# A change to a kernel

A Trainium2 kernel in raw Bass. Each change is traced through the code before it is run; then its result is given, and at the end why.

## The inputs

From the reference program:

~~~python
D_MODEL = 2048
BATCH = 1
SEQ = 512
DEPTH = 1
D_MIX = D_MODEL
SSM_WIDTH = D_MIX // 2
SSM_GROUP = 16
SSM_GROUPS = SSM_WIDTH // SSM_GROUP
SSM_STATE = 64
SSM_CHUNK = 128
DIFF_WIDTH = D_MIX // 4
DIFF_HEADS = 4
DIFF_HEAD_DIM = DIFF_WIDTH // (2 * DIFF_HEADS)
DIFF_V_DIM = 2 * DIFF_HEAD_DIM
XATTN_WIDTH = D_MIX - SSM_WIDTH - DIFF_WIDTH
XATTN_HEADS = 4
XATTN_HEAD_DIM = XATTN_WIDTH // XATTN_HEADS
MEM_TOKENS = 256
ROPE_THETA = 10000.0
Q_BLOCK = 128
NORM_EPS = 1e-6
MASK_VALUE = -1e30
_first_inputs = first_inputs
_narrow_inputs = first_inputs
CHUNK = 64
MIX_WIDTH = D_MODEL
CONV_WIDTH = MIX_WIDTH // 2
CONV_GROUPS = 16
CONV_K = 3
GLA_WIDTH = MIX_WIDTH - CONV_WIDTH
GLA_HEADS = 4
GLA_DK = GLA_WIDTH // 2
GLA_HEAD_K = GLA_DK // GLA_HEADS
GLA_HEAD_V = GLA_WIDTH // GLA_HEADS
GLA_RANK = 16
GLA_TAU = 16.0
EPS = 1e-6
SPLIT_SIZES = (CONV_WIDTH, CONV_WIDTH, CONV_WIDTH, CONV_WIDTH,
               GLA_DK, GLA_DK, GLA_WIDTH, GLA_WIDTH, GLA_RANK)
N_KV = 4
def setup_inputs(seed=0):
    out = dict(first_inputs(seed))
    for name, value in second_inputs(seed + 1).items():
        if name != "x":
            out[name + "_2"] = value
    for name, value in third_inputs(seed + 2).items():
        if name != "x":
            out[name + "_3"] = value
    return out
def setup_inputs(seed=0):
    import zlib
    import numpy as np
    out = dict(_drawn_inputs(seed))
    spreads = {}
    factors = {'norm_g_2': 8.0,
     'conv_b_2': 8.0,
     'gla_w_up_2': 8.0,
     'gla_b_gate_2': 64.0,
     'gla_norm_g_2': 49.886}
    for name, (base, spread) in spreads.items():
        noise = np.random.default_rng([zlib.crc32(name.encode()), seed]).standard_normal(out[name].shape)
        drawn = base * np.exp(spread * noise) if base else spread * noise
        out[name] = __import__('jax').numpy.asarray(drawn.astype(out[name].dtype))
    for name, factor in factors.items():
        out[name] = (out[name] * factor).astype(out[name].dtype)
    return out
~~~

## The kernel

This version passes the check below. Parts that the changes do not touch are left out, as marked.

~~~python
import concourse.bass as bass
from concourse import mybir
from contextlib import ExitStack
import math
F32 = mybir.dt.float32
F32R = mybir.dt.float32r
I32 = mybir.dt.int32
ALU = mybir.AluOpType
ACT = mybir.ActivationFunctionType
AX = mybir.AxisListType
P = 128
SEQ = 512
D = 2048
KT = D // P
TT = SEQ // P
NC = 512
# ... lines 17 to 41 left out
def wo_columns(st):
    if st[0] == "wor":
        return slice(D - 256, D)
    return slice(st[2] * NC, min((st[2] + 1) * NC, D - 256))
# ... lines 46 to 58 left out
        before = self.freed[b]
# ... lines 60 to 64 left out
        b, _, before, _ = self.at[stage, key]
# ... lines 66 to 75 left out
        b, _, _, after = self.at[stage, key]
        return self.free[b], after
    def half_released(self, stage, key=0):
        b, _, _, after = self.at[stage, key]
# ... lines 80 to 109 left out
def block1(K):
    nc, T, ps, bk = K.nc, K.T, K.ps, K.bk
    hT, yT, X = K.A_kt, K.B_kt, K.X
# ... lines 113 to 184 left out
    mix, gain_post, junk = w("mix", TT, D), w("gain_post", D), w("junk", 4, NC)
    U_d = nc.dram_tensor("u_blocks", (P, S_G, S_B), F32).ap()
    KD = nc.dram_tensor("taps", (S_H, S_G, 2 * P), F32).ap()
    CA_d = nc.dram_tensor("out_matrices", (S_C, P, S_CG * P), F32).ap()
    Y_d = nc.dram_tensor("y_channels", (S_G, S_H, S_L, S_B), F32).ap()
# ... lines 190 to 206 left out
    K.paired_tiles[1] = ut[0:2]
# ... lines 208 to 212 left out
    K.tiles[mt[0]]["after"] += [(("m_turn", tt), k4) for tt in range(2) for k4 in range(KT // 4)]
# ... lines 214 to 231 left out
    K.mids[qt[0][1]], K.mids[qt[0][2]] = [("rope", 0, 0)], [("rope", 0, 1)]
# ... lines 233 to 258 left out
        K.mids[tq] = [("vturn", h)] + attention_steps(n)
        script += [tq] + attention_steps(n + 1)
        K.mids[tk] = [("rope", h + 1, 0), p2.pop(0)]
        script += [tk] + attention_steps(n + 2)
        K.mids[tv] = [("rope", h + 1, 1), p2.pop(0)]
        script += [tv] + attention_steps(n + 3)
        n += 4
    K.mids[xt[0]] = [("vturn", DF_H - 1)] + attention_steps(n)
    script += [xt[0], p2.pop(0)] + attention_steps(n + 1)
    K.mids[xt[1]] = attention_steps(n + 2)
# ... lines 269 to 273 left out
        K.mids[t_] = attention_steps(n) if n < len(units) + 3 else []
# ... lines 275 to 281 left out
    K.mids[gs[7]] = K.mids[gs[7]] + [("ych_parts", 0)]
    K.wo_order[1] = [4, 5, 6, 7, 0, 1, 2, 3]
# ... lines 284 to 311 left out
    s_pre, s_par, s_tab = K.sem("norm_pre_loaded"), K.sem("b1_params"), K.sem("b1_tables")
    s_mem = K.sem("mem_loaded")
    K.s_mem = s_mem
# ... lines 315 to 339 left out
    def pool_params(pool):
        n = 0
        vec_of = lambda ap: ap.rearrange("o (k p) -> p (o k)", p=P)
        with nc.allow_non_contiguous_dma(reason="small per-channel parameters"):
# ... lines 344 to 350 left out
            for dst, src in ((norm_mem, vec_of(T["norm_mem"])), (b_glu, vec_of(T["b_glu"])),
                             (subln, T["diff_subln"].rearrange("o d -> d o")), (invf, T["c_invf"]), (sgn, T["c_sgn"]),
                             (d_skip[0:S_H, :], T["ssm_d"][0].rearrange("g h -> h g"))):
                pool.dma_start(dst, src).then_inc(s_par, 16)
                n += 16
        K.par_count[1] = n
# ... lines 357 to 439 left out
    def pool_wo(pool, st):
        if st[2] == 0:
            pool.wait_ge(K.y_done, K.y_base[1] + KT)
# ... lines 443 to 593 left out
    def act_tile(act, L, st):
        _, _, name, i = st
        b = ps(st)
        if name == "glu":
            if i >= 2:
                act.wait_ge(K.y_done, K.y_base[1] + 8 + i - 1)
# ... lines 600 to 627 left out
        elif name == "gd":
            ins = nc.scalar.activation(yT[:, 8 + i, :], b, ACT.Silu)
        elif name == "gx":
            ins = nc.scalar.activation(yT[:, 12 + i, :], b, ACT.Silu)
        elif name == "gs":
            ins = nc.scalar.activation(yT[:, i, :], b, ACT.Silu)
# ... lines 634 to 692 left out
        L(nc.scalar.activation(pc_re, pc_re, ACT.Copy, scale=sgn[:, 1:2]))
        L(nc.scalar.activation(pc_im, pc_im, ACT.Copy, scale=-1.0))
# ... lines 695 to 780 left out
    K.act_wo_row[1] = K.act_row_square[1] = act_wo_row
# ... lines 782 to 821 left out
    def vec_m_turn(vec, L, st):
        tt = st[1]
        if tt == 0:
            vec.wait_ge(s_par, K.par_count[1])
# ... lines 826 to 851 left out
    def vec_ss_3(vec, L, st):
# ... lines 853 to 857 left out
        vec.wait_ge(s_par, K.par_count[1])
# ... lines 859 to 920 left out
    def vec_rope_tab(vec, L, st):
        vec.wait_ge(s_tab, 48)
        vec.wait_ge(s_par, K.par_count[1])
# ... lines 924 to 1040 left out
    def vec_tile(vec, L, st):
        _, _, name, i = st
        if name == "glu":
# ... lines 1044 to 1047 left out
            y = yT[:, i, :].rearrange("p (b j) -> p j b", j=S_L)
            nc.vector.tensor_tensor(y, y, s_.rearrange("p (j b) -> p j b", b=S_B), ALU.mult).then_inc(K.y_done, 1)
# ... lines 1050 to 1113 left out
    def vec_at_o(vec, L, st):
# ... lines 1115 to 1117 left out
        y = yT[:, 8 + i, :]
# ... lines 1119 to 1125 left out
        vec.sem_inc(K.y_done, 1)
# ... lines 1127 to 1133 left out
    K.vec_wo_row[1] = vec_wo_row
# ... lines 1135 to 1142 left out
    K.y_base[1] = K.y_count
    K.y_count += KT
    K.mix_parts[1] = (K.A_parts.rearrange("p (k t) -> p k t", t=SEQ), K.B_parts.rearrange("p (k t) -> p k t", t=SEQ))
    K.sq_junk[1], K.wo_releases[1] = junk, 2
    K.wo_src[1] = (T["w_out"][0], yT)
    K.params[1] = pool_params
    def mix_wait(act, g):
        if g == 4:
            act.wait_ge(*bk.filled(gs[7]))
        act.wait_ge(K.y_done, K.y_base[1] + (8 if g >= 4 else 8 + 2 * g + 2))
    K.mix_wait[1] = mix_wait
# ... lines 1154 to 1175 left out
GLA_NC = SEQ // GLA_CH
GLA_TAU = 16.0
def block2(K):
    nc, T, ps, bk = K.nc, K.T, K.ps, K.bk
    yT, X = K.A_kt, K.X
    h_hi = K.B_parts.rearrange("p (k t) -> p k t", t=SEQ)
    h_lo = K.X_parts.rearrange("p t (k c) -> p t k c", c=P)
    x_keep = nc.dram_tensor("x_keep_2", (SEQ, D), F32).ap()
    s_keep = [K.sem(f"x_rows{tt}_kept_2") for tt in range(TT)]
    s_back = K.sem("x_back_2")
    h_whole = K.X.rearrange("p t (k c) -> p t k c", c=P)
    def norm_parts(k4, tt):
        four = slice(4 * k4, 4 * k4 + 4)
        return h_hi[:, four, tt * P:(tt + 1) * P], h_whole[:, tt, four, :], h_lo[:, tt, four, :]
    def norm_gain_wait(act, tt):
        act.wait_ge(s_par, K.par_count[2])
        act.wait_ge(s_keep[tt], 16)
    K.norm_parts[2], K.norm_gain_wait[2] = norm_parts, norm_gain_wait
    a = K.arena()
    v = a("b2_v", 2, TT, GLA_VD)
    r = a("b2_r", 2, 2, NC)
    ab = a("b2_ab", NC)
    gd = a("b2_gd", NC)
    q = a("b2_q", 2, NC)
    k = a("b2_k", 2, NC)
    mn = a("b2_mn", NC)
    bcum = a("b2_bcum", NC)
    dec = a("b2_dec", GLA_NC)
    kd = a("b2_kd", NC)
    kn = a("b2_kn", TT, P)
    state = a("b2_state", GLA_NC, GLA_VD)
    sq = a("b2_sq", 2, NC)
    rs = a("b2_rs", NC)
    w_up = a("w_up", C2_DK)
    assert a.at[0] <= WORK - (ADA_SLOTS + 1) * ADA_W
    a = K.arena()
    tmp_h = a("b2_ch", 2, NC)
    tmp_u = a("b2_u", 2, NC + 2)
    tmp_y = a("b2_y", 2, NC)
    tmp_z = a("b2_z", 2, NC)
    fg = K.work[:, 2 * D:3 * D]
    prm = K.keep(16 + 24 + 8 + 4 + 8)
    norm_g, conv_w, conv_b = prm[:, 0:16], prm[:, 16:40], prm[:, 40:48]
    b_gate, gla_g = prm[:, 48:52], prm[:, 52:60]
    K.norm_gain[2] = (norm_g, None)
    col, c0 = {}, 0
    for n, w in (("ch", 1024), ("cb", 1024), ("cc", 1024), ("cz", 1024),
                 ("gq", 512), ("gk", 512), ("gv", 1024), ("gr", 1024), ("gd", 16)):
        col[n] = c0
        c0 += w
    def tile(name, i, mode="T", w=P):
        st = ("tile", 2, name, i)
        K.tile(st, [(T["w_in_2"][0], col[name] + i * w, w)], mode, w, h_hi, SEQ, lo=h_lo)
        return st
    script = [("norm", 2, tt) for tt in range(TT)]
    script.append(tile("gd", 0, w=16))
    K.tiles[script[-1]]["beside"] = 16
    K.after_norm(script[-1], 2)
    K.paired_tiles[2] = [script[-1], ("tile", 2, "gk", 0)]
    heads = []
    for h in range(GLA_H):
        heads.append([tile("gk", h), tile("gq", h), tile("gv", h, "N", GLA_VD),
                      tile("gr", 2 * h), tile("gr", 2 * h + 1)])
    convs = [[tile(n, i) for n in ("ch", "cc", "cb", "cz")] for i in range(8)]
    for h in range(GLA_H):
        t = heads[h]
        script += [t[0], ("gla_gate", h), t[1], ("gla_kt", h), t[2], ("gla_u", h), t[3], ("gla_o", h), t[4],
                   ("gla_ss", h)]
    for c in convs:
        script += c
    script += [("wo", 2, n) for n in range(4)]
    script += [("final", 2, tt) for tt in range(TT)]
    for st in script:
        if st[0] == "gla_gate":
            K.uses[st] = [("x", "S", 2)]
        elif st[0] == "gla_kt":
            K.uses[st] = [("t", "S", 1)]
        elif st[0] == "gla_u":
            K.uses[st] = [((half, par), "S", 1) for half in range(2) for par in range(2)]
        elif st[0] == "gla_o":
# ... lines 1256 to 1261 stand in the diff
    s_kd = K.sem("gla_kd_ready")
    s_state = K.sem("gla_state_ready")
    s_sq = K.sem("gla_squares_ready")
    s_act = K.sem("gla_act_ready")
    s_vec = K.sem("gla_vec_ready")
    s_conv = K.sem("conv_vec_done")
    def pool_params(pool):
        n = 0
        with nc.allow_non_contiguous_dma(reason="small per-channel parameters"):
            for dst, src in ((norm_g, T["norm_g_2"].rearrange("o (k p) -> p (o k)", p=P)),
                             (conv_b, T["conv_b_2"].rearrange("o (k p) -> p (o k)", p=P)),
                             (b_gate, T["gla_b_gate_2"].rearrange("o (k p) -> p (o k)", p=P)),
                             (gla_g, T["gla_norm_g_2"].rearrange("o h (j p) -> p (o h j)", p=P)),
                             (conv_w[:, 0:8], T["conv_w_2"][0, 0:1].rearrange("o (k p) -> p (o k)", p=P)),
                             (conv_w[:, 8:16], T["conv_w_2"][0, 1:2].rearrange("o (k p) -> p (o k)", p=P)),
                             (conv_w[:, 16:24], T["conv_w_2"][0, 2:3].rearrange("o (k p) -> p (o k)", p=P))):
                pool.dma_start(dst, src).then_inc(s_par, 16)
                n += 16
        K.par_count[2] = n
    def pool_norm(pool, st):
        _, _, tt = st
        g = K.blocks.index(2)
        if tt == 0:
            if g > 0:
                pool.wait_ge(K.y_done, K.y_base[1] + KT)
            pool.dma_start(w_up[0:16, :], T["gla_w_up_2"][0]).then_inc(s_up, 16)
            pool.dma_start(w_up[16:32, :], T["gla_w_up_2"][0]).then_inc(s_up, 16)
            pool.dma_start(K.reset[:, :], T["c_reset"].partition_broadcast(P)).then_inc(s_up, 16)
        if g == 0:
            pool.wait_ge(K.s_x[tt], 16)
        else:
            pool.wait_ge(K.x_done, (g - 1) * TT + tt + 1)
        pool.dma_start(x_keep[tt * P:(tt + 1) * P, :], X[:, tt, :]).then_inc(s_keep[tt], 16)
# ... lines 1295 to 1300 stand in the diff
    def pe_gate(pe, st):
        h = st[1]
        pe.wait_ge(*bk.released(("tile", 2, "gd", 0)))
        if h == 0:
            pe.wait_ge(s_up, 48)
        bk.take(pe, st, "x")
        nc.tensor.matmul(ps(st, "x"), lhsT=w_up[0:32, h * P:(h + 1) * P], rhs=gd[0:32, :], start=True,
                         stop=True).then_inc(bk.full_sem(st, "x"), 1)
    def pe_kt(pe, st):
        h = st[1]
        pe.wait_ge(s_kd, h + 1)
        bk.take(pe, st, "t")
        for tt in range(TT):
            mm = nc.tensor.transpose(ps(st, "t")[:, tt * P:(tt + 1) * P], kd[:, tt * P:(tt + 1) * P], K.ident[:, :])
        mm.then_inc(bk.full_sem(st, "t"), 1)
    def pe_u(pe, st):
        h = st[1]
        pe.wait_ge(*bk.released(("gla_kt", h), "t"))
        for half in range(2):
            pe.wait_ge(*bk.released(("tile", 2, "gv", h), half))
        for half in range(2):
            for par in range(2):
                bk.take(pe, st, (half, par))
                for j in range(2):
                    tt = 2 * half + j
                    rows = slice(par * GLA_CH, (par + 1) * GLA_CH)
                    mm = nc.tensor.matmul(ps(st, (half, par))[:, j * GLA_VD:(j + 1) * GLA_VD], lhsT=kn[rows, tt, :],
                                          rhs=v[rows, h % 2, tt, :], start=True, stop=True)
                mm.then_inc(bk.full_sem(st, (half, par)), 1)
    def pe_o(pe, st):
        h = st[1]
        pe.wait_ge(s_state, h + 1)
        pe.wait_ge(*bk.released(("tile", 2, "gq", h)))
        for vt in range(2):
            bk.take(pe, st, vt)
            for c in range(GLA_NC):
                mm = nc.tensor.matmul(ps(st, vt)[:, c * GLA_CH:(c + 1) * GLA_CH],
                                      lhsT=state[:, c, vt * P:(vt + 1) * P],
                                      rhs=q[:, h % 2, c * GLA_CH:(c + 1) * GLA_CH], start=True, stop=True)
            mm.then_inc(bk.full_sem(st, vt), 1)
    def pe_ss(pe, st):
        h = st[1]
        pe.wait_ge(s_sq, 2 * h + 2)
        bk.take(pe, st, "s")
        for vt in range(2):
            mm = nc.tensor.matmul(ps(st, "s"), lhsT=K.ones[:, :], rhs=sq[:, vt, :], start=(vt == 0), stop=(vt == 1))
        mm.then_inc(bk.full_sem(st, "s"), 1)
    def act_tile(act, L, st):
        _, _, name, i = st
        b = ps(st)
        if name in ("gd", "gq", "gk", "gv", "gr", "ch", "cz"):
            act.wait_ge(*bk.filled(st))
        if name == "gd":
            ins = nc.scalar.activation(gd[0:32, :], b[0:32, :], ACT.Copy)
        elif name == "gq":
            if i >= 2:
                act.wait_ge(*bk.filled(("gla_o", i - 2), 1))
            ins = nc.scalar.activation(q[:, i % 2, :], b, ACT.Copy, scale=GLA_K ** -0.5)
        elif name == "gk":
            if i >= 2:
                act.wait_ge(s_kd, i - 1)
            ins = nc.scalar.activation(k[:, i % 2, :], b, ACT.Copy)
        elif name == "gv":
            if i >= 2:
                act.wait_ge(*bk.filled(("gla_u", i - 2), (1, 1)))
            for half in range(2):
                act.wait_ge(*bk.filled(st, half))
                nc.scalar.activation(v[:, i % 2, 2 * half:2 * half + 2, :], ps(st, half).rearrange("p (t n) -> p t n", n=GLA_VD),
                                     ACT.Copy).then_inc(bk.free_sem(st, half), 1)
            return
        elif name == "gr":
            h, j = i // 2, i % 2
            if h >= 2:
                act.wait_ge(K.y_done, K.y_base[2] + 2 * (h - 2) + 2)
            ins = nc.scalar.activation(r[:, h % 2, j, :], b, ACT.Silu)
        elif name == "ch":
            if i >= 2:
                act.wait_ge(s_conv, 2 * (i - 2) + 1)
            else:
                act.wait_ge(K.y_done, K.y_base[2] + 8)
# ... lines 1381 to 1388 left out
    def act_gate(act, L, st):
        h = st[1]
        if h == 0:
            act.wait_ge(s_par, K.par_count[2])
# ... lines 1393 to 1407 left out
    def act_o(act, L, st):
        h = st[1]
        for vt in range(2):
            act.wait_ge(*bk.filled(st, vt))
            if h >= 1 and vt == 0:
                act.wait_ge(*bk.filled(("gla_ss", h - 1), "s"))
                act.wait_ge(K.y_done, K.y_base[2] + 2 * h)
# ... lines 1415 to 1417 left out
    def act_ss(act, L, st):
        h = st[1]
        act.wait_ge(*bk.filled(st, "s"))
        if h >= 1:
            act.wait_ge(K.y_done, K.y_base[2] + 2 * h)
# ... lines 1423 to 1426 left out
    def vec_tile(vec, L, st):
        _, _, name, i = st
        b = ps(st)
        if name == "cc":
            vec.wait_ge(*bk.filled(st))
            vec.wait_ge(*bk.released(("tile", 2, "ch", i)))
            if i == 0:
                L(nc.vector.memset(tmp_u[:, :, 0:2], 0.0))
                vec.wait_ge(s_par, K.par_count[2])
            u, y = tmp_u[:, i % 2, :], tmp_y[:, i % 2, :]
            nc.vector.tensor_tensor(u[:, 2:NC + 2], b, tmp_h[:, i % 2, :], ALU.mult).then_inc(bk.free_sem(st), 1)
            vec.wait_ge(*bk.released(st))
            L.settle()
            nc.vector.tensor_scalar(y, u[:, 0:NC], conv_w[:, i:i + 1], conv_b[:, i:i + 1], ALU.mult, ALU.add).then_inc(s_conv, 1)
            vec.wait_ge(s_conv, 2 * i + 1)
            for j in (1, 2):
                L(nc.vector.scalar_tensor_tensor(y, u[:, j:NC + j], conv_w[:, 8 * j + i:8 * j + i + 1], y, ALU.mult, ALU.add))
# ... lines 1444 to 1449 left out
        elif name == "cz":
            vec.wait_ge(*bk.released(st))
            y = tmp_y[:, i % 2, :]
            nc.vector.tensor_tensor(yT[:, i, :], y, tmp_z[:, i % 2, :], ALU.mult).then_inc(K.y_done, 1)
            vec.wait_ge(K.y_done, K.y_base[2] + 8 + i + 1)
            vec.sem_inc(s_conv, 1)
    def vec_gate(vec, L, st):
        h = st[1]
        if h == 0:
            vec.wait_ge(s_par, K.par_count[2])
        vec.wait_ge(*bk.half_released(st, "x"))
        L(nc.vector.tensor_scalar(mn[:, :], ps(st, "x"), b_gate[:, h:h + 1], 0.0, ALU.add, ALU.min))
        L.settle()
        vec.sem_inc(bk.free_sem(st, "x"), 1)
        vec.wait_ge(s_act, 4 * h + 1)
        L(nc.vector.tensor_tensor(mn[:, :], mn[:, :], ab[:, :], ALU.subtract))
        L.settle()
        L(nc.vector.tensor_tensor_scan(bcum[:, :], K.reset[:, :], mn[:, :], 0.0, ALU.mult, ALU.add))
        L.settle()
        b3 = bcum.rearrange("p (c l) -> p c l", l=GLA_CH)
        nc.vector.tensor_tensor(mn.rearrange("p (c l) -> p c l", l=GLA_CH),
                                b3[:, :, GLA_CH - 1:GLA_CH].to_broadcast([P, GLA_NC, GLA_CH]), b3,
                                ALU.subtract).then_inc(s_vec, 1)
        vec.wait_ge(s_act, 4 * h + 3)
        vec.wait_ge(*bk.released(("tile", 2, "gk", h)))
        if h >= 1:
            vec.wait_ge(*bk.filled(("gla_kt", h - 1), "t"))
        nc.vector.tensor_tensor(kd[:, :], k[:, h % 2, :], mn[:, :], ALU.mult).then_inc(s_kd, 1)
        vec.wait_ge(s_kd, h + 1)
    def vec_u(vec, L, st):
        h = st[1]
        if h >= 1:
            vec.wait_ge(*bk.filled(("gla_o", h - 1), 1))
        for c in range(GLA_NC):
            tt, par = c // 2, c % 2
            key, j = (tt // 2, par), tt % 2
            u = ps(st, key)[:, j * GLA_VD:(j + 1) * GLA_VD]
            if j == 0:
                vec.wait_ge(*bk.filled(st, key))
            if c == 0:
                L(nc.vector.tensor_copy(state[:, 0, :], u))
            else:
                ins = nc.vector.scalar_tensor_tensor(state[:, c, :], state[:, c - 1, :], dec[:, c:c + 1], u, ALU.mult, ALU.add)
                L(ins)
            L.settle()
            if j == 1:
                vec.sem_inc(bk.free_sem(st, key), 1)
        vec.sem_inc(s_state, 1)
    def vec_ss(vec, L, st):
        h = st[1]
        vec.wait_ge(s_act, 4 * h + 4)
        L(nc.vector.reciprocal(rs[:, :], rs[:, :]))
        L.settle()
        for vt in range(2):
            o = ps(("gla_o", h), vt)
            nc.vector.tensor_tensor(sq[:, vt, :], o, rs[:, :], ALU.mult).then_inc(bk.free_sem(("gla_o", h), vt), 1)
            vec.wait_ge(*bk.released(("gla_o", h), vt))
            vec.wait_ge(*bk.released(("tile", 2, "gr", 2 * h + vt)))
            nc.vector.scalar_tensor_tensor(yT[:, 8 + 2 * h + vt, :], sq[:, vt, :], gla_g[:, 2 * h + vt:2 * h + vt + 1],
                                           r[:, h % 2, vt, :], ALU.mult, ALU.mult).then_inc(K.y_done, 1)
    def vec_wo_row(vec, L, st, tt):
        c = wo_columns(st)
        if st[0:3] == ("wo", 2, 0) and tt == 0:
            vec.wait_ge(s_back, 16 * TT)
            vec.wait_ge(s_fg, 16)
        whole = K.work[:, tt * NC:tt * NC + c.stop - c.start]
        if st[0:3] != ("wo", 2, 0):
            vec.wait_ge(K.s_sq, K.square_no["first", ("wo", 2, st[2] - 1 if st[0] == "wo" else 3), tt])
        vec.wait_ge(*bk.filled(st, tt))
        nc.vector.tensor_tensor(whole, ps(st, tt)[:, 0:c.stop - c.start], X[:, tt, c], ALU.add).then_inc(bk.free_sem(st, tt), 1)
        vec.wait_ge(*bk.released(st, tt))
        nc.vector.tensor_tensor(X[:, tt, c], whole, fg[:, c], ALU.mult).then_inc(s_scaled, 1)
    K.vec_wo_row[2] = vec_wo_row
    def act_square_whole(act, st, tt):
        act.wait_ge(*bk.released(st, tt))
        c = wo_columns(st)
        K.act_square(act, st, tt, K.work[:, tt * NC:tt * NC + c.stop - c.start])
    def act_square_scaled(act, st, tt):
        act.wait_ge(s_scaled, TT * (st[2] if st[0] == "wo" else 4) + tt + 1)
        K.act_square(act, st, tt, X[:, tt, wo_columns(st)], second=True)
    def act_wo_row(act, st, tt):
        act_square_whole(act, st, tt)
        act_square_scaled(act, st, tt)
    K.act_wo_row[2], K.act_row_square[2], K.act_row_square_2[2] = act_wo_row, act_square_whole, act_square_scaled
    def vec_final(vec, L, st):
        tt = st[2]
        vec.wait_ge(*bk.filled(("norm", 3, tt), KT // 4 - 1))
        nc.vector.tensor_scalar(X[:, tt, :], X[:, tt, :], K.rstd_out[:, tt:tt + 1], None, ALU.mult).then_inc(K.x_done, 1)
# ... lines 1538 to 1544 stand in the diff
    K.wait_gain[2] = lambda vec: vec.wait_ge(s_par, K.par_count[2])
    K.stage("pe", gla_gate=pe_gate, gla_kt=pe_kt, gla_u=pe_u, gla_o=pe_o, gla_ss=pe_ss)
    K.stage("act", tile2=act_tile, gla_gate=act_gate, gla_kt=act_kt, gla_o=act_o, gla_ss=act_ss)
    K.stage("vec", tile2=vec_tile, gla_gate=vec_gate, gla_u=vec_u, gla_ss=vec_ss, final2=vec_final)
    K.wo_src[2] = (T["w_out_2"][0], yT)
    return script
M_H, M_HD, M_CH, M_TAPS = 4, 256, 64, 4
M_NC = SEQ // M_CH
M_W = M_H * M_HD
N_H, N_G, N_HD = 16, 4, 64
N_HPG = N_H // N_G
C_LEN, C_STEP, C_HID = 32, 16, 128
N_CMP = (SEQ - C_LEN) // C_STEP + 1
ADA_W = 1024
ADA_SLOTS = 4
ADA_PARTS = 3 * D // ADA_W
ADA_KP = KT
def ada_stages():
    out = []
    for part in range(ADA_PARTS):
        out += [("ada", part, kp) for kp in range(ADA_KP)] + [("ada_sum", part)]
    return out
def modulation(K):
    nc, T, ps, bk = K.nc, K.T, K.ps, K.bk
    cT, sc = K.keep(KT), K.keep(KT)
    b_ada, mod = K.keep(3 * KT), K.keep(3 * KT)
    K.mod = mod
    s_c, s_sc = K.sem("c_loaded"), K.sem("silu_c_ready")
    s_used, s_acc = K.sem("ada_slot_used"), K.sem("ada_part_ready")
    slots = K.work[:, WORK - ADA_SLOTS * ADA_W:].rearrange("p (s c) -> p s c", c=ADA_W)
    acc = K.work[:, WORK - (ADA_SLOTS + 1) * ADA_W:WORK - ADA_SLOTS * ADA_W]
    s_load = [K.sem(f"ada_slot{i}_loaded") for i in range(ADA_SLOTS)]
    K.s_mod = s_mod = K.sem("modulation_ready")
    def pool_params(pool):
        with nc.allow_non_contiguous_dma(reason="small per-channel parameters"):
            pool.dma_start(cT, T["c_3"].rearrange("o (k p) -> p (o k)", p=P)).then_inc(s_c, 16)
            pool.dma_start(b_ada, T["b_ada_3"].rearrange("o (k p) -> p (o k)", p=P)).then_inc(s_c, 16)
    def pool_ada(pool, st):
        _, part, kp = st
        n = ADA_KP * part + kp
        if n == 0 and 1 in K.blocks:
            pool.wait_ge(K.y_done, K.y_base[1] + KT)
        if n >= ADA_SLOTS:
            pool.wait_ge(s_used, n - ADA_SLOTS + 1)
        pool.dma_start(slots[:, n % ADA_SLOTS, :],
                       T["w_ada_3"][0][kp * P:(kp + 1) * P, part * ADA_W:(part + 1) * ADA_W]).then_inc(s_load[n % ADA_SLOTS], 16)
    def act_ada(act, L, st):
        if st[1:] == (0, 0):
            act.wait_ge(s_c, 32)
            nc.scalar.activation(sc, cT, ACT.Silu).then_inc(s_sc, 1)
    def vec_ada(vec, L, st):
        _, part, kp = st
        if (part, kp) == (0, 0):
            vec.wait_ge(s_sc, 1)
        if part >= 1 and kp == 0:
            vec.wait_ge(*bk.filled(("ada_sum", part - 1)))
        n = ADA_KP * part + kp
        w = slots[:, n % ADA_SLOTS, :]
        vec.wait_ge(s_load[n % ADA_SLOTS], 16 * (n // ADA_SLOTS + 1))
        if kp == 0:
            ins = nc.vector.tensor_scalar(acc[:, :], w, sc[:, 0:1], None, ALU.mult)
        else:
            ins = nc.vector.scalar_tensor_tensor(acc[:, :], w, sc[:, kp:kp + 1], acc[:, :], ALU.mult, ALU.add)
        ins.then_inc(s_used, 1)
        vec.wait_ge(s_used, ADA_KP * part + kp + 1)
    def pe_sum(pe, st):
        part = st[1]
        pe.wait_ge(s_used, ADA_KP * (part + 1))
        bk.take(pe, st)
        n = ADA_W // P
        for m in range(n):
            mm = nc.tensor.matmul(ps(st)[:, m:m + 1], lhsT=acc[:, m * P:(m + 1) * P], rhs=K.ones[:, 0:1], start=True, stop=True)
        mm.then_inc(bk.full_sem(st), 1)
    def vec_sum(vec, L, st):
        part, n = st[1], ADA_W // P
        vec.wait_ge(*bk.filled(st))
        if part == 0:
            vec.wait_ge(s_c, 32)
        sl = slice(part * n, (part + 1) * n)
        nc.vector.tensor_tensor(mod[:, sl], ps(st)[:, 0:n], b_ada[:, sl], ALU.add).then_inc(bk.free_sem(st), 1)
# ... lines 1625 to 1628 left out
    K.c_params = pool_params
# ... lines 1630 to 1633 left out
def block3(K):
    nc, T, ps, bk = K.nc, K.T, K.ps, K.bk
    yT, X = K.B_kt, K.X
# ... lines 1637 to 1643 left out
    K.norm_parts[3] = norm_parts
    K.norm_gain_wait[3] = lambda act, tt: act.wait_ge(s_bq, 1)
# ... lines 1646 to 1653 left out
    K.norm_gain[3] = (gain, K.mod[:, 0:KT])
# ... lines 1655 to 1700 left out
    def gated(i):
        return beside[:, i, :] if i < 6 else K.reset[:, :] if i == 6 else yT[:, 7, :]
# ... lines 1703 to 1730 left out
    K.paired_tiles[3] = [script[-1], ("tile", 3, "kvc", 0)]
# ... lines 1732 to 1783 left out
    K.wo_order[3] = [4, 5, 6, 7, 0, 1, 2, 3]
    K.wo_mids[3, 0] = {0: [num[3]], 2: [tr[3], ("mix_parts", 3, 3)], 4: [("wo_gate", 3, n) for n in range(4)]}
# ... lines 1786 to 1815 left out
    s_par = K.sem("b3_params")
# ... lines 1817 to 1842 left out
    aside = nc.dram_tensor("gates_aside", (EARLY, P, SEQ), F32).ap()
    x_keep = nc.dram_tensor("x_keep", (SEQ, D), F32).ap()
    def pool_params(pool):
# ... lines 1846 to 1861 left out
        with nc.allow_non_contiguous_dma(reason="small per-channel parameters"):
            for dst, src in loads:
                pool.dma_start(dst, src).then_inc(s_par, 16)
                n += 16
        K.par_count[3] = n
# ... lines 1867 to 1900 left out
    def pool_wo(pool, st):
        if st[2] == 0:
            pool.wait_ge(K.y_done, K.y_base[3] + KT)
# ... lines 1904 to 1941 left out
    def pe_cmp(pe, st):
        for i in range(N_G):
            pe.wait_ge(*bk.released(("tile", 3, "kvc", i)))
        pe.wait_ge(s_par, K.par_count[3])
# ... lines 1946 to 2078 left out
    after = [[(0, slice(0, 3 * P))], [(1, slice(0, 2 * P)), (2, slice(2 * P, 3 * P))]]
# ... lines 2080 to 2105 left out
    def act_tile(act, L, st):
# ... lines 2107 to 2131 left out
        if name in ("gates", "kvc") and i == 0:
            act.wait_ge(s_par, K.par_count[3])
# ... lines 2134 to 2152 left out
        else:
            ins = nc.scalar.activation(yT[:, 8 + i, :], b, ACT.Silu, bias=bias["nz"][:, i:i + 1])
# ... lines 2155 to 2261 left out
    def wait_gain(vec):
        vec.wait_ge(s_par, K.par_count[3])
# ... lines 2264 to 2419 left out
    def vec_nsa_o(vec, L, st):
# ... lines 2421 to 2423 left out
        y = yT[:, 8 + gj, :]
# ... lines 2425 to 2427 left out
        vec.sem_inc(K.y_done, 1)
# ... lines 2429 to 2500 left out
    def vec_ml_t(vec, L, st):
        h = st[1]
        for j in range(2):
# ... lines 2504 to 2514 left out
            nc.vector.tensor_tensor(gated(i), y, gated(i), ALU.mult).then_inc(K.y_done, 1)
            vec.wait_ge(K.y_done, K.y_base[3] + 8 + i + 1)
# ... lines 2517 to 2526 left out
    def act_wo_gate(act, L, st):
        n = st[2]
        act.wait_ge(*bk.filled(st, "g"))
        if n == 0:
            act.wait_ge(K.y_done, K.y_base[3] + KT)
        nc.scalar.activation(gate_sb[:, n * NC:(n + 1) * NC], ps(st, "g"), ACT.Copy).then_inc(bk.free_sem(st, "g"), 1)
    def vec_wo_row(vec, L, st, tt):
# ... lines 2534 to 2539 left out
        t = K.work[:, tt * NC:tt * NC + w]
# ... lines 2541 to 2543 left out
    K.act_wo_row[3] = K.act_row_square[3] = K.act_wo_square
    K.vec_wo_row[3] = vec_wo_row
# ... lines 2546 to 2562 left out
    K.sq_junk[3] = K.hn[:, 1, :].rearrange("p (a c) -> p a c", c=NC)
    K.mix_parts[3] = (K.A_parts.rearrange("p (k t) -> p k t", t=SEQ), K.B_parts.rearrange("p (k t) -> p k t", t=SEQ))
    K.wo_src[3] = (T["w_out_3"][0], yT)
    K.y_base[3] = K.y_count
    def mix_wait(act, g):
        act.wait_ge(*bk.filled(MZ[7]))
        act.wait_ge(K.y_done, K.y_base[3] + (8 if g >= 4 else 8 + 2 * g + 2))
    K.mix_wait[3] = mix_wait
# ... lines 2571 to 2575 left out
    K.params[3] = all_params
    K.wait_gain[3] = wait_gain
    K.mix_src[3] = lambda g: [(slice(2 * g, 2 * g + 2), beside[:, 2 * g:2 * g + 2, :])] if g < 3 else \
        [(slice(6, 7), gated(6).unsqueeze(1)), (slice(7, 8), yT[:, 7:8, :])] if g == 3 else [(slice(2 * g, 2 * g + 2), yT[:, 2 * g:2 * g + 2, :])]
# ... lines 2580 to 2591 left out
SUMS = D // NC + 1
PAR = 656
class Kit:
    def __init__(self, nc, ctx, T):
# ... lines 2596 to 2598 left out
        self.norm_gain, self.par_count, self.wo_src = {}, {}, {}
        self.y_base, self.y_count = {}, 0
# ... lines 2601 to 2606 left out
        self.wo_mids, self.mids, self.wo_order, self.mix_wait, self.mix_src = {}, {}, {}, {}, {}
# ... lines 2608 to 2634 left out
    def tile(self, st, srcs, mode, w, act, n, kt=KT, bias=None, after=(), releases=1, lo=None,
             lo_from=0, full=None):
# ... lines 2637 to 2643 left out
        self.tiles[st]["after"] += [(("norm", blk, tt), k4) for tt in range(rows) for k4 in range(KT // 4)]
def build(nc, T, out, blocks):
    with ExitStack() as ctx:
        K = Kit(nc, ctx, T)
        A, K.A_parts = K.rounded("A", KT * SEQ)
        B, K.B_parts = K.rounded("B", KT * SEQ)
        K.A, K.B = A, B
        K.A_kt = A.rearrange("p (k t) -> p k t", t=SEQ)
        K.B_kt = B.rearrange("p (k t) -> p k t", t=SEQ)
        K.memT = None
        X, K.X_parts = K.rounded("X", TT, D)
        K.X = X
        ring, ring_lo = K.rounded("ring", RING, SLOT)
        ring_hi = K.sb("ring_hi", RING, SLOT, dt=F32R)
        K.work, K.work_parts = K.rounded("work", WORK)
        K.ident = K.sb("ident", P)
        K.ones = K.sb("ones", P)
        K.reset = K.sb("reset", SEQ)
        K.eps = K.sb("eps", 1)
        K.rstd = K.sb("rstd", TT)
        K.blocks, K.modulated = list(blocks), False
        K.par = K.sb("par", PAR)
        K.hn = K.work[:, 0:2 * D].rearrange("p (a d) -> p a d", d=D)
        K.row_scale = {nxt: K.work[:, at:at + TT * P].rearrange("p (t c) -> p t c", c=P) for nxt, at in ((2, 6 * D), (3, 3 * D))}
        K.sq = K.sb("square_sums", TT, SUMS)
        K.sq_2 = K.work[:, 4 * D:4 * D + TT * SUMS].rearrange("p (t n) -> p t n", n=SUMS)
        K.out_squared = K.work[:, 4 * D + TT * SUMS:4 * D + TT * SUMS + TT]
        K.rstd_out = K.sb("rstd_out", TT)
        banks = [ctx.enter_context(nc.psum_tensor(f"bank{i}", [P, NC], F32)) for i in range(8)]
        full = [K.sem(f"bank{i}_full") for i in range(8)]
        free = [K.sem(f"bank{i}_free") for i in range(8)]
        K.bk = bk = Banks(full, free)
# ... lines 2676 to 2678 left out
        s_yhi, s_ylo = K.sem("mix_upper_ready"), K.sem("mix_lower_ready")
        K.s_const = K.sem("constants_ready")
        s_made = K.sem("constants_made")
        K.s_x = s_x = [K.sem(f"x_rows{tt}_loaded") for tt in range(TT)]
        K.s_hn = s_hn = K.sem("normed_rows_ready")
        K.s_ss = s_ss = K.sem("square_sums_ready")
        K.s_ms = s_ms = K.sem("mean_squares_ready")
        K.s_rt = s_rt = K.sem("root_ready")
        K.y_done = K.sem("mixed_tile_done")
        K.x_done = K.sem("x_rows_done")
        s_out = K.sem("rows_stored")
        act_step, vec_step = K.sem("act_step"), K.sem("vec_step")
        K.act_step, K.vec_step = act_step, vec_step
        K.ps = lambda st, key=0: banks[bk.bank(st, key)][:, :]
# ... lines 2693 to 2704 left out
        K.act_square, K.s_sq, K.squared = act_square, s_sq, squared
# ... lines 2706 to 2708 left out
        K.act_wo_square = act_wo_square
# ... lines 2710 to 2791 left out
        K.quiet = ("scan", 0) if ("scan", 0) in script else script[0]
# ... lines 2793 to 2809 left out
        before, earlier, ahead, slots = ("x_parts", TT - 1), ("x_parts", TT - 1), {}, []
# ... lines 2811 to 2905 left out
        K.slot_ap = lambda st, sub=0: slot_view[st, sub](ring)
# ... lines 2907 to 2911 left out
        K.slot_loaded = lambda st, sub=0: (loaded[slot_of[st, sub]], slot_value[st, sub])
# ... lines 2913 to 3063 left out
                    mm.then_inc(bk.full_sem(st, 1 if t["mode"] == "N" and w > P else 0), 1)
# ... lines 3065 to 3114 left out
        def _(act):
# ... lines 3116 to 3118 left out
            for st in script:
# ... lines 3120 to 3152 left out
                elif st[0] == "mix_parts":
                    _, blk, g = st
                    K.mix_wait[blk](act, g)
# ... lines 3156 to 3223 left out
def kernel(**inputs):
# ... lines 3225 to 3229 left out
    for name, a in {**inputs, **constants()}.items():
        a = np.ascontiguousarray(a)
        arrays[f"in_{name}"] = a
        T[name] = nc.dram_tensor(f"in_{name}", a.shape, mybir.dt.from_np(a.dtype), kind="ExternalInput").ap()
    out = nc.dram_tensor("out_x", (1, SEQ, D), F32, kind="ExternalOutput").ap()
    build(nc, T, out, [b for b, name in ((1, "w_in"), (2, "w_in_2"), (3, "w_in_3")) if name in inputs])
    return run(nc, [arrays], core_ids=[0]).results[0]["out_x"]
~~~

## The check

Each version is built for the chip and then run in the instruction-level simulator with its race detector on. The run must end, and the outputs must be finite and agree with the reference within bounds. A version can fail by a data race, a semaphore race, a deadlock, NaN or inf, wrong values, a read of memory that it has not written, or a refusal by the build. The simulator fills memory that was never written with NaN and refuses most reads of bytes that still belong to an earlier tile.

## Change 1, to the kernel above

~~~diff
--- before.py
+++ after.py
@@ -1256,6 +1256,7 @@
             K.uses[st] = [(0, "S", 2), (1, "S", 2)]
         elif st[0] == "gla_ss":
             K.uses[st] = [("s", "S", 1)]
+    dbg = nc.dram_tensor("dbg", (P, KT * NC), F32).ap()
     s_par = K.sem("b2_params")
     s_fg, s_scaled = K.sem("final_gain_2_loaded"), K.sem("rows_scaled_2")
     s_up = K.sem("gate_weights_loaded")
@@ -1295,6 +1296,8 @@
     def pool_wo(pool, st):
         if st[2] == 0:
             pool.wait_ge(K.y_done, K.y_base[2] + KT)
+            pool.dma_start(dbg, yT.rearrange("p k t -> p (k t)")).then_inc(s_par, 16)
+            pool.wait_ge(s_par, K.par_count[2] + 16)
             for tt in range(TT):
                 pool.dma_start(X[:, tt, :], x_keep[tt * P:(tt + 1) * P, :]).then_inc(s_back, 16)
             pool.dma_start(fg, T["final_g_2"].partition_broadcast(P)).then_inc(s_fg, 16)
@@ -1538,7 +1541,7 @@
     K.sq_junk[2] = K.hn[:, 1, :].rearrange("p (a c) -> p a c", c=NC)
     K.mix_parts[2] = (K.B_parts.rearrange("p (k t) -> p k t", t=SEQ), K.A_parts.rearrange("p (k t) -> p k t", t=SEQ))
     K.y_base[2] = K.y_count
-    K.mix_wait[2] = lambda act, g: act.wait_ge(K.y_done, K.y_base[2] + KT)
+    K.mix_wait[2] = lambda act, g: act.wait_ge(s_par, K.par_count[2] + 16)
     K.y_count += 16
     K.params[2] = pool_params
     K.stage("pool", norm2=pool_norm, wo2=pool_wo)
~~~

### Trace

1. The diff, in order.
- Hunk 1 adds the DRAM tensor `dbg`, shape (128, KT*NC) = (128, 8192), F32.
- Hunk 2, in `pool_wo` for `st[2] == 0`: after the `K.y_done` wait, a Pool DMA copies `yT` to `dbg` and increments `s_par` by 16. Pool then waits for `K.par_count[2] + 16`, ahead of the four X reloads and the `fg` load.
- Hunk 3: `K.mix_wait[2]` on Activation waits on `s_par` instead of `K.y_done`.

2. Shapes and legality. `yT` is `K.A_kt`, a view of A with KT * SEQ = 16 * 512 = 8192 elements per partition. Regrouping (k t) gives 128 x 8192, equal to `dbg`. A is SBUF and `dbg` is DRAM, both reachable by DMA. The first result of `K.rounded` is used for X exactly where F32 rows are moved by DMA, so F32 is the expected type. The DRAM size is 4 MiB. No SBUF is added.

3. Are all bytes of `yT` written before the dump? `vec_ss` writes tiles 8 + 2h + vt, h = 0..3: 8, 9, then up to 15. `vec_tile` for "cz" writes tiles 0..7. Each write covers 512 columns and increments `K.y_done`. For conv i = 0 Vector waits base + 9, and for i = 7 base + 16. Pool waits for base + KT = base + 16, so the dump starts after all sixteen writes have completed.

4. Numbers on `s_par`. The tuple in `pool_params` has norm_g, conv_b, b_gate, gla_g and three conv_w parts, so 7 DMAs and `K.par_count[2]` = 112. The new target is 128, and exactly eight DMAs of 16 reach it. Reaching 128 needs every one of them in full, including the dump.

5. Can the eighth DMA stand in for an unfinished parameter load at a wait for 112? The Trainium skill's DMA page warns that two transfers in flight on one semaphore can do that. The printed waits for 112 are in `norm_gain_wait`, `wait_gain`, `act_gate` and `vec_gate` at h = 0, and `vec_tile` "cc" at i = 0. Each precedes some tile that `K.y_done` counts, and Pool issues the dump only after all sixteen. All seven loads had therefore landed before the eighth was issued. This semaphore question closes.

6. Is `K.par_count[2]` known when the lambda runs? It is set while Pool's parameters are traced, and `act_gate` and `vec_gate` already take the same entry during their own traces. The lambda reads it only when called in the mix_parts branch, later in the script than those uses.

7. Memory hazard. `K.mix_parts[2]` names B_parts and A_parts, and A_parts belongs to the same `rounded` allocation as `yT`. A split written there during the dump would collide with the DMA's read. Activation calls `K.mix_wait[blk](act, g)` for every g, and it now passes only at 128, after the dump has completed. Vector's share of the split stands in omitted lines; the names `s_yhi` and `s_ylo` suggest that it follows Activation's upper part.

8. Was ordering lost with the removed `K.y_done` wait? The chain is Vector's last `K.y_done` increment, Pool's wait at base + 16, the dump's issue, its completion on `s_par`, and Activation's wait at 128. It still orders Activation after every yT write. Vector's conv writes also follow the released or filled banks of their tiles, so PE's reads of h_hi in B_parts have ended too. For g = 0, a middle g and the last g the same value applies, and later calls find it met.

9. Does the new dependence form a cycle? Activation's mix_parts now needs Pool to reach ("wo", 2, 0). Printed Pool work before it is `pool_norm`, whose row waits concern x rows, and `pool_ada`, which from n = 4 waits for `s_used` from Vector. Ada stages placed between mix_parts and wo 0 could close the loop: Vector held behind `s_yhi`, Pool held behind `s_used`. The merged script's placement is left out. The printed block 2 script ends its cz tiles directly before wo, and nothing printed puts ada stages in that gap. Ada stages finished earlier need only earlier Vector work.

10. Neighbours on Pool. The X reloads and `fg` start later by the dump's duration. `vec_wo_row` waits for `s_back` = 64 and `s_fg` = 16, so delay alone is harmless. The dump reads A, while the reloads write X, so they share no bytes. Nothing reads `dbg`, and only one DMA writes it.

11. Weighing. No fault follows from the printed lines. The riskiest access is the dump's read of `yT` against the in-place split, closed by `act.wait_ge(s_par, K.par_count[2] + 16)`. The remaining risk is a deadlock through the unseen script placement. The forecast is a pass with unchanged values.

Verdict before the run: it passes the check (chance of passing: 82 in 100).

### Result

The version passed the check.

## Why change 1 passed

A near version failed with a data race:

~~~text
RaceCondition: Single-core race (core 0)
WRITE(A_parts) without proper synchronization with prior op READ(A) that updates b2_params to 128, but this WRITE only waited on b2_params >= 112. The prior op is SDMA packets on SWDGE queue 0 (qPoolDynamic) engines 0,1,2,3,4,5,6,7,8,9,10,11,12,13,14,15 (#490 on engine 0).
Prior Instruction I-1651 :  PL DMACopy wait:S[mixed_tile_done]>=32 out=[dt.float32@dbg_set:[[8192, 128], [1, 8192]]] in=[dt.float32@A_set:[[8192, 128], [1, 8192]]] queue=qPoolDynamic mode=Copy oob_is_err=True cce_op=AluOpType.bypass single_packet=False ant_dge_precooked=False  update:S[b2_params]+=16
[cut]
~~~

From that version to this one:

~~~diff
--- before.py
+++ after.py
@@ -1542,5 +1542,5 @@
     K.mix_parts[2] = (K.B_parts.rearrange("p (k t) -> p k t", t=SEQ), K.A_parts.rearrange("p (k t) -> p k t", t=SEQ))
     K.y_base[2] = K.y_count
-    K.mix_wait[2] = lambda act, g: act.wait_ge(K.y_done, K.y_base[2] + KT)
+    K.mix_wait[2] = lambda act, g: act.wait_ge(s_par, K.par_count[2] + 16)
     K.y_count += 16
     K.params[2] = pool_params
~~~

The place that could break is the in-place split of the mixed tiles. The added DMA reads all of `yT`, which is `K.A_kt`, while `K.mix_parts[2]` names `K.A_parts`, the other view of the same `K.rounded` allocation. In this version `K.mix_wait[2]` makes Activation wait for `s_par` at `K.par_count[2] + 16`. Seven parameter loads of 16 give 112, so the target is 128, reached only when the dump has landed in full.

That wait also keeps what the old one gave. Pool issues the dump after `pool.wait_ge(K.y_done, K.y_base[2] + KT)`, so 128 on `s_par` implies that all sixteen `yT` writes are done.

The near version kept `act.wait_ge(K.y_done, K.y_base[2] + KT)`. Both the dump and the split were then released by the same count and nothing ordered them. The message names this: the prior op, `I-1651`, waits for `S[mixed_tile_done]>=32`, reads `A_set` and brings `b2_params` to 128, while the write to `A_parts` had waited only for 112. The one differing line replaces that wait.

The deciding rule, that an engine's write must be ordered after the completion of a DMA that reads the same bytes, comes from the message, and the Trainium skill's DMA page agrees that only the full increment means completion.

On a chip. No chip run of this version is shown, and a pass in the simulator leaves that open.

The trace in hindsight. The forecast was right. Step 7 decided it, with step 4's recount of 7 * 16 = 112 and 128, both confirmed by the message; step 8 showed that the replaced wait lost nothing.

Step 5 is too wide in "Each precedes some tile that `K.y_done` counts": the waits in `K.wait_gain[2]` and in `norm_gain_wait` are printed without their call sites, so that part is a guess. Step 9's list of the printed Pool work before wo 0 leaves out block 1's `pool_wo` and the waits of `pool_norm` and `pool_ada` for `K.y_base[1] + KT`; these need only block 1's tiles, so they add no cycle. Step 7 rests on left-out lines for Vector's share of the split, and step 9 for the merged script's placement.

The pass settles, for the simulator, the doubts about a deadlock, about the second half of the split and about `K.par_count[2]` being set when the lambda runs.

To carry over. When a DMA that reads a buffer is added ahead of an in-place rewrite by another engine, check that the rewrite is ordered after that DMA's completion, directly or through another engine's wait, and that the new wait still implies whatever the replaced wait guaranteed.
